# A change to a kernel

A Trainium2 kernel in raw Bass. Each change is traced through the code before it is run; then its result is given, and at the end why.

## The inputs

From the reference program:

~~~python
D_MODEL = 1024
BATCH = 1
SEQ = 256
DEPTH = 1
GRID_W = 64
CTX_LEN = 256
MIX_W = D_MODEL
POOL_W = MIX_W // 2
SSM_W = MIX_W - POOL_W
POOL_WINDOWS = (2, 4, 8, 16)
POOL_GROUPS = len(POOL_WINDOWS)
POOL_GW = POOL_W // POOL_GROUPS
SSM_GROUP = 16
SSM_GROUPS = SSM_W // SSM_GROUP
SSM_STATE = 64
N_EXPERTS = 32
N_EXPERT_GROUPS = 4
EXPERTS_PER_GROUP = N_EXPERTS // N_EXPERT_GROUPS
TOP_K = 2
D_EXPERT = D_MODEL // 2
ROUTE_BLOCK = 128
EPS = 1e-6
DT_MIN = 0.001
DT_MAX = 0.1
N_MOD = 6
kernel_name = "hybrid_pool_s5_moe_prefix_dit"
_drawn_inputs = setup_inputs
def setup_inputs(seed: int = 0) -> dict:
    key = jax.random.key(seed)
    ks = jax.random.split(key, 32)
    nrm = lambda k, shape, s: jax.random.normal(k, shape, jnp.float32) * s
    D = D_MODEL
    G, P, I = SSM_GROUPS, SSM_STATE, SSM_GROUP
    a_im_init = jnp.broadcast_to(math.pi * jnp.arange(P, dtype=jnp.float32), (DEPTH, 2, G, P))
    return {
        "x": nrm(ks[0], (BATCH, SEQ, D), 1.0),
        "c": nrm(ks[1], (BATCH, D), 1.0),
        "ctx": nrm(ks[2], (BATCH, CTX_LEN, D), 1.0),
        "c_ctx": nrm(ks[3], (D,), 1.0),
        "w_mod": nrm(ks[4], (DEPTH, D, N_MOD * D), 0.5 * D ** -0.5),
        "b_mod": nrm(ks[5], (DEPTH, N_MOD * D), 0.02),
        "g_mix": 1.0 + nrm(ks[6], (DEPTH, D), 0.02),
        "g_ffn": 1.0 + nrm(ks[7], (DEPTH, D), 0.02),
        "w_in": nrm(ks[8], (DEPTH, D, MIX_W), D ** -0.5),
        "w_out": nrm(ks[9], (DEPTH, MIX_W, D), MIX_W ** -0.5),
        "w_pool": nrm(ks[10], (DEPTH, POOL_GROUPS, POOL_GW, POOL_GW), POOL_GW ** -0.5),
        "s_pool": 1.0 + nrm(ks[11], (DEPTH, POOL_W), 0.02),
        "ssm_a_re": -0.5 + nrm(ks[12], (DEPTH, 2, G, P), 0.01),
        "ssm_a_im": a_im_init + nrm(ks[13], (DEPTH, 2, G, P), 0.01),
        "ssm_log_dt": jax.random.uniform(ks[14], (DEPTH, 2, G), jnp.float32, math.log(DT_MIN), math.log(DT_MAX)),
        "ssm_b_re": nrm(ks[15], (DEPTH, 2, G, P, I), (2 * I) ** -0.5),
        "ssm_b_im": nrm(ks[16], (DEPTH, 2, G, P, I), (2 * I) ** -0.5),
        "ssm_c_re": nrm(ks[17], (DEPTH, 2, G, I, P), (2 * P) ** -0.5),
        "ssm_c_im": nrm(ks[18], (DEPTH, 2, G, I, P), (2 * P) ** -0.5),
        "ssm_d": nrm(ks[19], (DEPTH, SSM_W), 1.0),
        "w_glu": nrm(ks[20], (DEPTH, SSM_W, SSM_W), SSM_W ** -0.5),
        "b_glu": nrm(ks[21], (DEPTH, SSM_W), 0.02),
        "w_router": nrm(ks[22], (D, N_EXPERTS), D ** -0.5),
        "b_router": nrm(ks[23], (N_EXPERTS,), 0.01),
        "w_gate": nrm(ks[24], (DEPTH, N_EXPERTS, D, D_EXPERT), D ** -0.5),
        "w_up": nrm(ks[25], (DEPTH, N_EXPERTS, D, D_EXPERT), D ** -0.5),
        "w_down": nrm(ks[26], (DEPTH, N_EXPERTS, D_EXPERT, D), D_EXPERT ** -0.5),
        "g_final": 1.0 + nrm(ks[27], (D,), 0.02),
    }
def setup_inputs(seed=0):
    import zlib
    import numpy as np
    out = dict(_drawn_inputs(seed))
    spreads = {}
    factors = {'ctx': 47.864,
     'c_ctx': 29.344,
     'g_mix': 3.061,
     's_pool': 3.651,
     'ssm_a_re': 62.56,
     'ssm_a_im': 19.977,
     'ssm_log_dt': 27.597,
     'ssm_b_re': 24.272,
     'ssm_b_im': 29.68,
     'ssm_c_re': 58.885,
     'ssm_c_im': 23.416,
     'b_glu': 46.817,
     'g_final': 9.646,
     'g_ffn': 4.044}
    for name, (base, spread) in spreads.items():
        noise = np.random.default_rng([zlib.crc32(name.encode()), seed]).standard_normal(out[name].shape)
        drawn = base * np.exp(spread * noise) if base else spread * noise
        out[name] = __import__('jax').numpy.asarray(drawn.astype(out[name].dtype))
    for name, factor in factors.items():
        out[name] = (out[name] * factor).astype(out[name].dtype)
    return out
~~~

## The kernel

This version passes the check below. Parts that the changes do not touch are left out, as marked.

~~~python
import itertools
import math
from contextlib import ExitStack
import numpy as np
import concourse.bass as bass
from concourse import mybir
ALU = mybir.AluOpType
ACT = mybir.ActivationFunctionType
AX = mybir.AxisListType
F32 = mybir.dt.float32
I32 = mybir.dt.int32
P = 128
GRID = 64
WINDOWS = (2, 4, 8, 16)
L = 8
SG = 16
SLOTS = 32
BIG = 65536.0
HUGE = 1e30
EPS = 1e-6
MAGIC = 12582912.0
TWO_PI = 6.283185307179586
PI_A = 6.28125
PI_B = float(np.float32(int((TWO_PI - PI_A) * 2 ** 21) / 2 ** 21))
PI_C = float(np.float32(TWO_PI - PI_A - PI_B))
C_ID, C_UP, C_ONE, C_IOTA, C_STACK, C_COLS = 0, 128, 256, 384, 512, 544
V_C, V_CC, V_GM, V_GF, V_SP, V_D, V_BG, V_B2, V_A = 0, 8, 16, 24, 32, 36, 40, 44, 52
V_COLS = V_A + 3 * 32
def shape_constants():
    k = np.zeros((P, C_COLS), np.float32)
    k[:, C_ID:C_ID + P] = np.eye(P)
    k[:, C_UP:C_UP + P] = np.triu(np.ones((P, P)), 1)
    k[:, C_ONE:C_ONE + P] = 1.0
    k[:, C_IOTA:C_IOTA + 4 * SLOTS] = np.arange(4 * SLOTS) % SLOTS
    k[:, C_STACK:C_STACK + 32] = np.tile(np.eye(32), (4, 1))
    return k
def pooling_matrices():
    t = np.arange(P)
    m = np.zeros((P, len(WINDOWS), P), np.float32)
    for g, w in enumerate(WINDOWS):
        row, at = t // GRID, t % GRID
        lo, hi = np.maximum(at - w // 2, 0), np.minimum(at + w // 2, GRID)
        inside = (row[:, None] == row[None, :]) & (at[:, None] >= lo[None, :]) & (at[:, None] < hi[None, :])
        m[:, g] = inside / (hi - lo)[None, :].astype(np.float32) - np.eye(P)
    return m.reshape(P, -1)
def hybrid_block(nc, x, ctx, w_mod, columns, ssm_bc, b_mod_rows, w_in, w_out, w_pool, w_glu, w_router, b_router,
                 w_gate, w_up, w_down, g_final, consts, pool_consts, out):
    D = x.shape[2]
    KD = D // P
    T = x.shape[1]
    NT = T // P
    NE = w_router.shape[1]
    NGRP = 4
    EPG = NE // NGRP
    F = w_gate.shape[3]
    FC = F // P
    ROOT_D = float(math.isqrt(D))
    NC = T // L
    assert ROOT_D * ROOT_D == D
    DG = 32
    GP = 16
    with ExitStack() as stack:
        def sb(name, floats, dt=F32):
            return stack.enter_context(nc.sbuf_tensor(name, [P, floats], dt))
        sems = {}
        def S(name):
            if name not in sems:
                sems[name] = stack.enter_context(nc.semaphore(name))
            return sems[name]
        wts = sb("wts", 2 * 12288)
        ra = sb("ra", 8192)
        rc = sb("rc", 8192)
        cb = sb("cb", 4096)
        ut = sb("ut", 2048)
        r2 = sb("r2", 2048)
# ... lines 76 to 87 left out
        ps = stack.enter_context(nc.psum_tensor("ps", [P, 8, 512], F32))
# ... lines 89 to 96 left out
        ST = wts[:, 4096:12288].rearrange("p (h d r g m) -> p h d r g m", h=2, d=2, r=2, g=8)
        WBs = wts[:, 12288:16384].rearrange("p (k n) -> p k n", k=KD)
        WBp = wts[:, 16384:20480].rearrange("p (k n) -> p k n", k=KD)
        TT = wts[:, 4096:8192].rearrange("p (t n) -> p t n", t=L)
        E = wts[:, 20480:20992]
# ... lines 102 to 111 left out
        SS = wts[:, 20480:24576]
        HP = ra[:, 2048:4096].rearrange("p (r g c) -> p r g c", r=2, g=DG)
        SA = rc[:, :].rearrange("p (d r g s j) -> p d r g s j", d=2, r=2, g=GP, s=L)
        MO = rc[:, :].rearrange("p (d r g n) -> p d r g n", d=2, r=2, g=GP)
        Br = cb[:, 0:1024].rearrange("p (d r g j) -> p d r g j", d=2, r=2, g=GP)
        CT = cb[:, 1024:2048].rearrange("p (d r g j) -> p d r g j", d=2, r=2, g=GP)
        BC = cb[:, 0:2048]
# ... lines 119 to 123 left out
        KS = cb[:, 2048:3072].rearrange("p (d q s j) -> p d q s j", d=2, q=4, s=L)
        KT = ra[:, 2048:3072].rearrange("p (d n) -> p d n", d=2)
        modrow = mr[:, :].rearrange("p (r n) -> p r n", r=3)
        LP = lam[:, :].rearrange("p (k r g) -> p k r g", k=9, r=2)
        PW = ps[:, 7, :].rearrange("p (d r g s) -> p d r g s", d=2, r=2, g=GP)
        LPv = LP.rearrange("p k r (d g) -> p d r g k", d=2)
        silc = sil[:, :].rearrange("p (k m) -> p k m", k=KD)
        MC = mcol[:, :].rearrange("p (v k q) -> p v k q", v=6, k=KD)
# ... lines 132 to 135 left out
        G = rc[:, 2048:3072].rearrange("p (q t c) -> p q t c", q=4, t=L)
# ... lines 137 to 143 left out
        x2 = rc[:, 6144:8192].rearrange("p (t d) -> p t d", t=NT)
# ... lines 145 to 153 left out
        oS = cb[:, 0:2048].rearrange("p (n d) -> p n d", n=4)
        PT = cb[:, 2592:2848].rearrange("p (t n) -> p t n", t=NT)
        Pm = cb[:, 2848:3104].rearrange("p (t e s) -> p t e s", t=NT, e=4)
        PG = cb[:, 3104:3360].rearrange("p (t e s) -> p t e s", t=NT, e=4)
        rt = cb[:, 2048:4096]
        NCOL = 4 * NE + 4
# ... lines 160 to 168 left out
        def tv(n):
            return vt[:, V_A + 32 * n:V_A + 32 * n + 32] if n <= T_LDT else tmpv[:, n, :]
        brb = rt[:, 0:NE]
        sc = rt[:, 32:96].rearrange("p (t e) -> p t e", t=NT)
# ... lines 173 to 184 left out
        sh2c = aux[:, 16:24]
        cvec = aux[:, 32:64]
        cpart = aux[:, 64:96]
        ctmp = wr[:, KD * NE:].rearrange("p (k e) -> p k e", k=KD)
        Wg = [wts[:, 12288 * b:12288 * b + 4096].rearrange("p (k f) -> p k f", k=KD) for b in range(2)]
        Wu = [wts[:, 12288 * b + 4096:12288 * b + 8192].rearrange("p (k f) -> p k f", k=KD) for b in range(2)]
        Wd = [v.rearrange("p (k d) -> p k d", k=FC)
              for v in (wts[:, 8192:12288], wts[:, 20480:24576], rc[:, 0:4096], rc[:, 4096:8192])]
        TURNS = (0, 1, 4, 5, 2, 3, 10, 11, 6, 7, 12, 13, 8, 9, 14, 15)
        SA_ORDER = ((0, 0), (1, 0), (0, 1), (1, 1))
        KK_BANK = (6, 0)
        S_BANK = (4, 5, 7)
        u_dram = nc.dram_tensor("u_scratch", [P, 2048], F32).ap()
        row_dram = nc.dram_tensor("row_scratch", [2, 2048], F32).ap()
        block = stack.enter_context(nc.Block())
        def gu_load(eng, b, e, half, which="gate up"):
            at = slice(4 * F * half, 4 * F * half + 4 * F)
            for name, dst, src in (("gate", Wg, w_gate), ("up", Wu, w_up)):
                if name in which:
                    eng.dma_start(dst[b].rearrange("p k f -> p (k f)")[:, at],
                                  src[0, e].rearrange("(p k) f -> p (k f)", k=KD)[:, at]).then_inc(S(f"gu_in{b}{half}"), 16)
        def down_load(eng, four, half, which=range(4)):
            at = slice(2 * D * half, 2 * D * half + 2 * D)
            for j in which:
                eng.dma_start(Wd[j].rearrange("p k d -> p (k d)")[:, at],
                              w_down[0, four(j)].rearrange("(p k) d -> p (k d)", k=FC)[:, at]).then_inc(S(f"down_in{half}"), 16)
        def down_load_one(eng, four, f):
            for j in range(4):
                eng.dma_start(Wd[j][:, f, :], w_down[0, four(j)].rearrange("(p k) d -> p k d", k=FC)[:, f, :]).then_inc(S(f"down_one{f}"), 16)
        def u8_load(eng, h, lags):
            for s in lags:
                eng.dma_start(ra[SG * s:SG * (s + 1), 0:2048].rearrange("i (g n) -> i g n", g=8)[:, :, 128 * h:128 * h + 128],
                              u_dram.rearrange("(g i) (w s n) -> w s i g n", g=8, w=2, s=L)[h, s]).then_inc(S(f"u8_in{h}"), 16)
        def store(eng, t, h):
            eng.dma_start(out[0, t * P:(t + 1) * P, 512 * h:512 * (h + 1)],
                          xn2[:, t, 512 * h:512 * (h + 1)]).then_inc(S("out_done"), 16)
        @block.sync
        def _(sp):
# ... lines 223 to 237 left out
            def mod_chunk(r, k):
                n = r * KD + k
                if r == 1:
                    sp.wait_ge(S("mod_used"), {8: 3, 9: 8, 10: 2}.get(n, n - 2))
                sp.dma_start(wm[n % 3], w_mod[0, k * P:(k + 1) * P, 2048 * r:2048 * (r + 1)]).then_inc(S(f"wmod_in{n % 3}"), 16)
            def last_third(j, gate):
                cols = slice(2048 * 2 + D * gate, 2048 * 2 + D * gate + D)
                sp.dma_start(wm2[j].rearrange("p (a n) -> p a n", a=2),
                             w_mod[0, 2 * j * P:2 * (j + 1) * P, cols].rearrange("(a p) n -> p a n", a=2)).then_inc(S(f"wblock_in{j}"), 16)
# ... lines 247 to 277 left out
            sp.wait_ge(S("pool_mm"), 2)
            gu_load(sp, 0, 0, 0, "up")
            for j in range(4):
                sp.wait_ge(S("mod2_used"), 2 * j + 2)
                last_third(j, 1)
            sp.wait_ge(S("y_mm"), 1)
            for t in range(NT):
                sp.dma_start(x2[:, t, :], x[0, t * P:(t + 1) * P]).then_inc(S(f"xres_in{t}"), 16)
            gu_load(sp, 0, 0, 1, "up")
            sp.wait_ge(S("hp_ready"), 1)
            for half in range(2):
                down_load(sp, lambda j: j, half, (1,))
            down_load(sp, lambda j: j, 0, (3,))
            sp.wait_ge(S("glu_mm"), 2)
            gu_load(sp, 1, 1, 0, "up")
            sp.wait_ge(S("mix_pool"), 1)
            for half in range(2):
                down_load(sp, lambda j: j, half, (0,))
            sp.wait_ge(S("mod2_used"), KD + 6)
            gu_load(sp, 0, 0, 0, "gate")
            gu_load(sp, 0, 0, 1, "gate")
            sp.wait_ge(S("mix_mm"), 4)
            gu_load(sp, 1, 1, 0, "gate")
            gu_load(sp, 1, 1, 1)
            sp.wait_ge(S("xa_ready"), 3)
            down_load(sp, lambda j: j, 0, (2,))
            sp.wait_ge(S("outs_started"), 1)
            sp.wait_ge(S("ss2_ready"), NT)
            down_load(sp, lambda j: j, 1, (3,))
            sp.wait_ge(S("h2_rows"), 2 * NT)
            down_load(sp, lambda j: j, 1, (2,))
            def second_two(i):
                for b in range(2):
                    for half in range(2):
                        sp.wait_ge(S("gu_half"), 8 * i + 2 * b + half + 1)
                        gu_load(sp, b, (4 * i + 2 + b) % NE, half)
            def downs(i, half):
                sp.wait_ge(S("down_mm" if half else "down_half"), 4 * i if half else i)
                down_load(sp, lambda j: (4 * i + j) % NE, half)
            def next_two(i):
                for b in range(2):
                    for half in range(2):
                        sp.wait_ge(S("gu_half"), 8 * i + 4 + 2 * b + half + 1)
                        gu_load(sp, b, (4 * i + 4 + b) % NE, half)
            second_two(0)
            next_two(0)
            downs(1, 0)
            downs(1, 1)
            second_two(1)
            next_two(1)
            sp.wait_ge(S("passes_ready"), 1)
            last_four = sp.value_load(pairs[0:1, 0:1], min_val=NE // 4 - 1, max_val=NE - 1)
            with sp.Fori(2, last_four) as i:
                downs(i, 0)
                second_two(i)
                downs(i, 1)
                next_two(i)
            second_two(last_four)
            downs(last_four, 0)
            sp.wait_ge(S("down_mm"), 4 * last_four)
            for f in (2, 3):
                down_load_one(sp, lambda j: (4 * last_four + j) % NE, f)
            for h in range(2):
                sp.wait_ge(S("fin_act"), h + 1)
# ... lines 342 to 346 left out
        def _(gp):
            gp.memset(cb[:, 2048:4096], 0.0).then_inc(S("cb_zero"), 1)
            gp.wait_ge(S("consts_set"), 2)
            for t in range(4):
# ... lines 351 to 355 left out
            def step(ins):
                steps[0] += 1
                ins.then_inc(S("pw_step"), 1)
                gp.wait_ge(S("pw_step"), steps[0])
# ... lines 360 to 381 left out
            for k in range(6):
# ... lines 383 to 397 left out
                step(gp.tensor_copy(pw_im[k][:, 32:64], pi))
            gp.sem_inc(S("pw_ready"), 1)
            gp.wait_ge(S("mo_powers"), 1)
            gp.dma_start(pmat, pool_consts.rearrange("p (g t) -> p g t", g=4)).then_inc(S("pmat_in"), 16)
            gp.dma_start(wrt, w_router.rearrange("(k p) e -> p k e", p=P)).then_inc(S("wr_in"), 16)
            gp.dma_start(ctmp, w_router.rearrange("(p k) e -> p k e", k=KD)).then_inc(S("wr2_in"), 16)
            def mod_bias():
                gp.wait_ge(S("mod2_used"), KD)
                for j in range(2):
                    a = acc[32 * j:32 * j + 1, 512 * j:512 * j + 512]
                    gp.tensor_tensor(a, a, modrow[32 * j:32 * j + 1, 2, :], ALU.add).then_inc(S("mod2_sum"), 1)
                    gp.wait_ge(S("mod2_sum"), j + 1)
# ... lines 410 to 412 left out
            gp.dma_start(brb, b_router.rearrange("(a d) -> a d", a=1).broadcast_to([P, NE])).then_inc(S("br_in"), 16)
            for t in range(NT):
                gp.wait_ge(S("ss2_ready"), t + 1)
                gp.tensor_scalar(ms2[:, t:t + 1], ms2[:, t:t + 1], 1.0 / D, EPS, ALU.mult, ALU.add).then_inc(S("ms2_ready"), 1)
                gp.wait_ge(S("ms2_ready"), t + 1)
                gp.tensor_tensor(rstd2[:, t:t + 1], ms2[:, t:t + 1], mhalf, ALU.pow).then_inc(S("rstd2_ready"), 1)
                if t == NT - 1:
                    gp.wait_ge(S("gate_mm"), 1)
                    gp.wait_ge(S("passes_ready"), 1)
                    gp.memset(oS, 0.0).then_inc(S("zeroed"), 1)
                    gp.memset(PT, 0.0).then_inc(S("zeroed"), 1)
            gp.dma_start(gfb, g_final.rearrange("(a d) -> a d", a=1).broadcast_to([P, D])).then_inc(S("gf_in"), 16)
            for t in range(NT):
                gp.wait_ge(S("ss2_ready"), NT + t + 1)
                gp.tensor_scalar(ms2[:, 2 + t:3 + t], ms2[:, 2 + t:3 + t], float(D * EPS), None, ALU.add).then_inc(S("ms2_ready"), 1)
                gp.wait_ge(S("ms2_ready"), NT + t + 1)
                gp.tensor_tensor(rstd2[:, 2 + t:3 + t], ms2[:, 2 + t:3 + t], mhalf, ALU.pow).then_inc(S("rstd2_ready"), 1)
        @block.tensor
        def _(pe):
            def mod_chunk(r, k, bank):
                n = r * KD + k
                if k == 0:
                    pe.wait_ge(S("bmod_in"), 16)
                    for j in range(4):
                        pe.matmul(ps[32 * j:32 * j + 32, bank, :], ones[32 * j:32 * j + 1, 0:32],
                                  modrow[32 * j:32 * j + 1, r, :], start=True, stop=False)
                w = wm[n % 3] if r else wm0[k]
                if r:
                    pe.wait_ge(S(f"wmod_in{n % 3}"), 16 * ((n - KD) // 3 + 1))
                else:
                    pe.wait_ge(S(f"wblock_in{k}"), 16)
                for j in range(4):
                    mm = pe.matmul(ps[32 * j:32 * j + 32, bank, :], silc[:, k, :], w[:, 512 * j:512 * j + 512],
                                   start=False, stop=(k == KD - 1))
                mm.then_inc(S("mod_used"), 1)
            def mod_turn(r, bank):
                pe.wait_ge(S("modrow"), r + 1)
                for b in range(4):
                    mm = pe.transpose(ps[:, bank, 128 * b:128 * b + 128], modrow[:, r, 128 * b:128 * b + 128], ident)
                mm.then_inc(S("mod_t"), 1)
# ... lines 453 to 467 left out
            def turn_x(k):
                if k >= 2:
                    pe.wait_ge(S("xt_copy"), k - 1)
                for t in range(4):
                    mm = pe.transpose(ps[:, 5 + k % 2, 128 * t:128 * t + 128], xc[:, t, P * k:P * k + P], ident)
                mm.then_inc(S("x_t"), 1)
# ... lines 474 to 519 left out
            def turn_kernels():
                pe.wait_ge(S("ks_ready"), 1)
                for d in range(2):
                    for q in range(4):
                        mm = pe.transpose(ps[:, d, 128 * q:128 * q + 128], KS[:, d, q].rearrange("p s j -> p (s j)"), ident)
                    mm.then_inc(S("kt_t"), 1)
# ... lines 526 to 543 left out
            def u_pool(t, ks):
                for k in ks:
                    mm = pe.matmul(ps[:, t, :], hT[:, k, 256 + P * t:256 + P * t + P], WBp[:, k, :],
                                   start=(k == 0), stop=(k == KD - 1))
                if k == KD - 1:
                    mm.then_inc(S("u_pool_mm"), 1)
# ... lines 550 to 611 left out
            def mix_pool(n, ks=range(4)):
                for k in ks:
                    mm = pe.matmul(ps[:, n, :], cat[:, k, P * (n // 2):P * (n // 2) + P],
                                   wo_pool[:, k, 512 * (n % 2):512 * (n % 2) + 512], start=(k == 0), stop=False)
                return mm
# ... lines 617 to 641 left out
            def scale_product():
                pe.wait_ge(S("mod2_sum"), 2)
                for h in range(2):
                    mm = pe.matmul(ps[:, 6 + h, :], ones, acc[:, 512 * h:512 * h + 512], start=True, stop=True)
                return mm
            def gate_product():
                pe.wait_ge(S("mod2_used"), 2 * KD)
                for h in range(2):
                    j = 2 + h
                    pe.matmul(ps[:, 6 + h, :], ones[32 * j:32 * j + 1, :], modrow[32 * j:32 * j + 1, 2, :], start=True, stop=False)
                    mm = pe.matmul(ps[:, 6 + h, :], ones, acc[:, 512 * j:512 * j + 512], start=False, stop=True)
                return mm
# ... lines 654 to 666 left out
            def start_output(n):
                t = n // 2
                pe.wait_ge(S("x2_ready"), t + 1)
                return pe.matmul(ps[:, n, :], ident, x2[:, t, 512 * (n % 2):512 * (n % 2) + 512], start=True, stop=False,
                                 skip_group_check=True)
            def turn_rows(t, half):
                pe.wait_ge(S("xa_ready"), 1 if t == 0 else 2 + half)
                for k in range(4 * half, 4 * half + 4):
                    mm = pe.transpose(ps[:, 4 + 2 * t + half, 128 * (k % 4):128 * (k % 4) + 128],
                                      hn[t][:, P * k:P * k + P], ident)
                mm.then_inc(S("xa_t"), 1)
            def logits(t):
                for k in range(KD):
                    if t == 0 or k < 4:
                        pe.wait_ge(S("xat_act"), 2 if t == 0 else 3)
                    else:
                        pe.wait_ge(S("xat_dve"), 1)
                    mm = pe.matmul(ps[:, 4 + t, 0:NE], xaT[:, t, k, :], wrt[:, k, :], start=(k == 0), stop=(k == KD - 1))
                mm.then_inc(S("logit_mm"), 1)
            pe.wait_ge(S("wo_ssm_in"), 16)
            for n in range(4):
                for k in range(4):
# ... lines 689 to 692 left out
                    if n == 0 and k == 3:
                        pe.wait_ge(S("a2b_ready"), 1)
                        pe.wait_ge(S("shift_prod"), 1)
                        pe.matmul(ps[:, 6, 0:NE], ones, cpart, start=True, stop=True).then_inc(S("shift_mm"), 1)
                    if n == 3 and k == 1:
                        turn_rows(0, 0)
# ... lines 699 to 707 left out
            start_output(1)
            gate_product().then_inc(S("gate_mm"), 1)
            start_output(2)
            pe.wait_ge(S("score"), 1)
            pe.wait_ge(S("chosen"), 1)
            counts = ps[:, 5, 0:4 * NE]
            pe.matmul(counts[:, 0:2 * NE], upper, msk.rearrange("p t e -> p (t e)"), start=True, stop=False, skip_group_check=True)
            pe.matmul(counts[:, 2 * NE:4 * NE], ones, msk.rearrange("p t e -> p (t e)"), start=False, stop=True,
                      skip_group_check=True).then_inc(S("count_mm"), 1)
            start_output(3).then_inc(S("outs_started"), 1)
            BANKS = (6, 7, 4, 5)
            TILE_ORDER = (0, 2, 1, 3)
            GATHER = (6, 7, 5, 6)
            def gather(r):
                for k in (2 * r, 2 * r + 1):
                    for t in range(NT):
                        o = ps[:, GATHER[r], 256 * (k % 2):256 * (k % 2) + 256].rearrange("p (e t s) -> p t e s", e=4, t=NT)[:, t]
                        mm = pe.matmul(o, h2P[:, t, k, :], Pm[:, t], start=True, stop=True, skip_group_check=True)
                mm.then_inc(S("gather_mm"), 1)
            def scatter(h):
                for t in range(NT):
                    pe.matmul(ps[:, 2 * t + h, :], PT[:, t, :], oS[:, 2 * h + t, :], start=False, stop=False, skip_group_check=True)
            pe.wait_ge(S("g2_ready"), 1)
            pe.wait_ge(S("slots"), 1)
            pe.wait_ge(S("h2_rows"), NT)
            gather(0)
            gather(1)
            def gate_up(i, j):
                b = j % 2
                if j >= 2:
                    pe.wait_ge(S("gu_copy"), 4 * i + j - 1)
                for k in range(KD):
                    if k % 4 == 0:
                        pe.wait_ge(S(f"gu_in{b}{k // 4}"), 64 * i + 32 * (j // 2) + 32)
                    if j == 0 and k == 0:
                        pe.wait_ge(S("out_copy"), 4 * i + 3)
                    if j == 0 and k % 2 == 0:
                        pe.wait_ge(S("xm_ready"), 4 * i + k // 2 + 1)
                    st = xm[:, k, j, :]
                    pe.matmul(ps[0:64, 4 + b, :], st, Wg[b][:, k, :], start=(k == 0), stop=(k == KD - 1))
                    mm = pe.matmul(ps[64:128, 4 + b, :], st, Wu[b][:, k, :], start=(k == 0), stop=(k == KD - 1))
                    if k % 4 == 3:
                        mm.then_inc(S("gu_half"), 1)
                    if j == 0 and k == 3:
                        pe.wait_ge(S("out_copy"), 4 * i + 4)
                        pe.wait_ge(S("h2_rows"), 2 * NT)
                        gather(2)
                        gather(3)
            def turn_hidden(i, j):
                pe.wait_ge(S("gu_copy"), 4 * i + j + 1)
                if j >= 2:
                    pe.wait_ge(S("hid_ready"), 4 * i + j - 1)
                for f in range(FC):
                    mm = pe.transpose(ps[:, 6 + j % 2, P * f:P * f + P], gu[:, j % 2, P * f:P * f + P], ident)
                mm.then_inc(S("hid_turn"), 1)
            def turn_gates(i):
                pe.wait_ge(S("gates"), i + 1)
                pe.wait_ge(S("gu_copy"), 4 * i + 4)
                for t in range(NT):
                    mm = pe.transpose(ps[:, 5, P * t:P * t + P], PG[:, t].rearrange("p e s -> p (e s)"), ident)
                mm.then_inc(S("pt_turn"), 1)
            def down(i, last):
                pe.wait_ge(S("hid_ready"), 4 * i + 4)
                for f in range(FC):
                    if last and f >= 2:
                        pe.wait_ge(S(f"down_one{f}"), 64)
                    elif f % 2 == 0:
                        pe.wait_ge(S(f"down_in{f // 2}"), 64 * i + 64)
                    for n in (TILE_ORDER if last else range(4)):
                        h, t = n // 2, n % 2
                        if f == 0 and n == 3:
                            pe.wait_ge(S("pt_copy"), i + 2)
                        for j in range(4):
                            mm = pe.matmul(ps[32 * j:32 * j + 32, BANKS[n], :], hid[:, j, f, SLOTS * t:SLOTS * t + SLOTS],
                                           Wd[j][:, f, 512 * h:512 * h + 512], start=(f == 0), stop=(f == FC - 1),
                                           skip_group_check=True)
                        if f == 1 and n == 3:
                            mm.then_inc(S("down_half"), 1)
                        if f == FC - 1:
                            mm.then_inc(S("down_mm"), 1)
            def four(i, last):
                gate_up(i, 0)
                gate_up(i, 1)
                turn_hidden(i, 0)
                gate_up(i, 2)
                turn_hidden(i, 1)
                pe.wait_ge(S("out_copy"), 4 * i + 4)
                pe.wait_ge(S("pt_copy"), i + 1)
                scatter(0)
                gate_up(i, 3)
                turn_hidden(i, 2)
                turn_hidden(i, 3)
                scatter(1)
                turn_gates(i)
                down(i, last)
                if not last:
                    pe.wait_ge(S("slots"), i + 2)
                    for r in range(2):
                        pe.wait_ge(S("out_copy"), 4 * i + 5 + r)
                        gather(r)
            four(0, False)
            pe.wait_ge(S("passes_ready"), 1)
            last_four = pe.value_load(pairs[0:1, 0:1], min_val=NE // 4 - 1, max_val=NE - 1)
            with pe.Fori(1, last_four) as i:
                four(i, False)
            four(last_four, True)
            pe.wait_ge(S("pt_copy"), last_four + 2)
            for at, n in enumerate(TILE_ORDER):
                h, t = n // 2, n % 2
                pe.wait_ge(S("out_copy"), 4 * last_four + 5 + at)
                pe.matmul(ps[:, 2 * t + h, :], PT[:, t, :], oS[:, n, :], start=False, stop=True,
                          skip_group_check=True).then_inc(S("y_ready"), 1)
        @block.scalar
        def _(act):
# ... lines 822 to 848 left out
            def copy_st(at):
                n = TURNS[at]
                act.wait_ge(S("sa_t"), at + 1)
                act.copy(ST[:, n // 2 % 2, n // 8, n // 4 % 2, 4 * (n % 2):4 * (n % 2) + 4, :],
                         ps[:, at % 2, :].rearrange("p (g m) -> p g m", g=4)).then_inc(S("st_copy"), 1)
            def copy_xt(k):
                act.wait_ge(S("x_t"), k + 1)
                act.activation(hT[:, k, :], ps[:, 5 + k % 2, :], ACT.Copy, scale=vt[:, V_GM + k:V_GM + k + 1]).then_inc(S("xt_copy"), 1)
# ... lines 857 to 864 left out
            def mod_rows(r, bank):
                act.wait_ge(S("mod_used"), KD * (r + 1))
                act.copy(modrow[:, r, :], ps[:, bank, :]).then_inc(S("modrow"), 1)
            def mod_columns(bank):
                act.wait_ge(S("mod_t"), 1)
                v = ps[:, bank, :].rearrange("p (b j m) -> p j b m", b=4, j=4)
                o = mcol[:, 0:32].rearrange("p (j b q) -> p j b q", j=4, b=4)
                for j in (2, 3):
                    mm = act.activation(o[:, j], v[:, j, :, 0:2], ACT.Identity, bias=ones[:, 0:1])
                mm.then_inc(S("mod_col"), 1)
                for j in (0, 1):
                    mm = act.copy(o[:, j], v[:, j, :, 0:2])
                mm.then_inc(S("mod_col"), 1)
# ... lines 878 to 890 left out
            def u_evacuate(q):
                act.wait_ge(S("u_ssm_mm"), q + 1)
                for h in range(2):
                    mm = act.copy(UTs[:, q // 2, :, q % 2, h, :], ps[:, 4 + q % 2, 256 * h:256 * h + 256].rearrange("p (c s) -> p s c", s=L))
                mm.then_inc(S("u_ssm_ev"), 1)
                if q % 2:
                    act.wait_ge(S("u_ssm_ev"), q + 1)
                    at = slice(1024 * (q // 2), 1024 * (q // 2) + 1024)
                    act.dma_start(u_dram[:, at], ut[:, at]).then_inc(S(f"u_out{q // 2}"), 16)
# ... lines 900 to 920 left out
            def toeplitz(ts):
                for t in ts:
                    if t:
                        act.dma_start(TT[0:SG * t, t, :], KT[SG * (L - 1 - t):SG * (L - 1), 0, :]).then_inc(S("toep_in"), 16)
                    act.dma_start(TT[SG * t:P, t, :], KT[0:SG * (L - t), 1, :]).then_inc(S("toep_in"), 16)
# ... lines 926 to 939 left out
            def up_copy(t):
                act.wait_ge(S("u_pool_mm"), t + 1)
                act.copy(uP[:, t, :], ps[:, t, :]).then_inc(S("uP_copy"), 1)
# ... lines 943 to 965 left out
            def square(t):
                act.wait_ge(S("x2_ready"), t + 1)
                act.activation(ra[:, 4096:5120], x2[:, t, :], ACT.Square, accum_out=ms2[:, t:t + 1]).then_inc(S("ss2_ready"), 1)
            def take_rows(t, half):
                act.wait_ge(S("xa_t"), 2 * t + half + 1)
                act.copy(xaT[:, t, 4 * half:4 * half + 4, :],
                         ps[:, 4 + 2 * t + half, :].rearrange("p (k q) -> p k q", k=4)).then_inc(S("xat_act"), 1)
# ... lines 973 to 979 left out
            act.activation(sc.rearrange("p t e -> p (t e)"), lg.rearrange("p t e -> p (t e)"), ACT.Sigmoid).then_inc(S("score"), 1)
            act.wait_ge(S("gate_mm"), 1)
            act.copy(g2b, ps[:, 6:8, :].rearrange("p a n -> p (a n)")).then_inc(S("g2_ready"), 1)
            GATHER = (6, 7, 5, 6)
            def take_gathered(n, r):
                act.wait_ge(S("gather_mm"), n + r + 1)
                act.copy(xm[:, 2 * r:2 * r + 2], ps[:, GATHER[r], :].rearrange("p (k e s) -> p k e s", k=2, e=4)).then_inc(S("xm_ready"), 1)
            def take_gate_up(i, j):
                act.wait_ge(S("gu_half"), 8 * i + 2 * j + 2)
                act.copy(gu[:, j % 2, :].rearrange("p (f q) -> p q f", f=FC),
                         ps[:, 4 + j % 2, :].rearrange("p (q f) -> p q f", f=FC)).then_inc(S("gu_copy"), 1)
            def silu(i, j):
                act.wait_ge(S("hid_turn"), 4 * i + j + 1)
                act.activation(silg[:, j % 2], ps[:, 6 + j % 2, :].rearrange("p (f n) -> p f n", f=FC)[:, :, 0:2 * SLOTS],
                               ACT.Silu).then_inc(S("silg_ready"), 1)
            def four(i):
                take_gathered(4 * i, 2)
                take_gathered(4 * i, 3)
                take_gate_up(i, 0)
                take_gate_up(i, 1)
                silu(i, 0)
                take_gate_up(i, 2)
                silu(i, 1)
                take_gate_up(i, 3)
                silu(i, 2)
                silu(i, 3)
                act.wait_ge(S("pt_turn"), i + 1)
                act.copy(PT, ps[:, 5, 0:T].rearrange("p (t n) -> p t n", t=NT)).then_inc(S("pt_copy"), 1)
            for r in range(2):
                take_gathered(0, r)
            act.wait_ge(S("zeroed"), 2)
            act.sem_inc(S("pt_copy"), 1)
            four(0)
            for r in range(2):
                take_gathered(4, r)
            act.wait_ge(S("passes_ready"), 1)
            last_four = act.value_load(pairs[0:1, 0:1], min_val=NE // 4 - 1, max_val=NE - 1)
            with act.Fori(1, last_four) as i:
                four(i)
                for r in range(2):
                    take_gathered(4 * i + 4, r)
            four(last_four)
            for t in range(NT):
                act.wait_ge(S("y_ready"), 2 * t + 2)
# ... lines 1024 to 1036 left out
        def _(dve):
            chain = [0]
            def link(ins):
                chain[0] += 1
                ins.then_inc(S("dve_link"), 1)
                dve.wait_ge(S("dve_link"), chain[0])
            def tt(o, a, b, op):
                return dve.tensor_tensor(o, a, b, op)
# ... lines 1045 to 1127 left out
            def take_kernels(d):
                dve.wait_ge(S("kk_mm"), d + 1)
                dve.tensor_copy(KS[:, d].rearrange("p q s j -> p (q s j)"), ps[:, KK_BANK[d], :]).then_inc(S("ks_copy"), 1)
# ... lines 1131 to 1147 left out
            def half(v, h):
                return v.rearrange("p n (x h g) -> p n x h g", x=4, h=2)[:, :, :, h, :]
            def factor(v, h, n):
                return v.rearrange("p (x h g) -> p x h g", x=4, h=2)[:, :, h, :].unsqueeze(1).broadcast_to([P, n, 4, 8])
# ... lines 1152 to 1178 left out
            def pair(v):
                return v.rearrange("p n (r g) -> p n r g", r=2)
# ... lines 1181 to 1209 left out
            def mod_sum(k, gate):
                dve.wait_ge(S(f"wblock_in{k // 2}"), 16 * (gate + 2))
                w = silc[:, k, 0:1]
                src = wm2[k // 2][:, D * (k % 2):D * (k % 2) + D]
                dst = acc[:, D * gate:D * gate + D]
                if k == 0:
                    dve.tensor_scalar(dst, src, w, None, ALU.mult).then_inc(S("mod2_used"), 1)
                else:
                    dve.wait_ge(S("mod2_used"), KD * gate + k)
                    dve.scalar_tensor_tensor(dst, src, w, dst, ALU.mult, ALU.add).then_inc(S("mod2_used"), 1)
# ... lines 1220 to 1245 left out
            def residual(t, at, n):
                tmp = g1x[t][:, at:at + n]
                v = ps[:, 2 * t:2 * t + 2, :].rearrange("p a n -> p (a n)")[:, at:at + n]
                link(tt(tmp, v, g1b[:, at:at + n], ALU.mult))
                return tt(x2[:, t, at:at + n], x2[:, t, at:at + n], tmp, ALU.add)
            def rows(t, half):
                dve.wait_ge(S("rstd2_ready"), t + 1)
                ks = slice(4 * half, 4 * half + 4)
                dve.scalar_tensor_tensor(h2P[:, t, ks].rearrange("p k q -> p q k"), hn[t].rearrange("p (q k) -> p q k", k=KD)[:, :, ks],
                                         rstd2[:, t:t + 1], sh2b.rearrange("p (q k) -> p q k", k=KD)[:, :, ks],
                                         ALU.mult, ALU.add).then_inc(S("h2_rows"), 1)
            def scaled(t, at, n):
                tt(hn[t][:, at:at + n], x2[:, t, at:at + n], A2b[:, at:at + n], ALU.mult).then_inc(S("xa_ready"), 1)
            def logit(t):
                dve.wait_ge(S("rstd2_ready"), t + 1)
                dve.wait_ge(S("shift_copy"), 1)
                dve.wait_ge(S("logit_mm"), t + 1)
                dve.scalar_tensor_tensor(lg[:, t], ps[:, 4 + t, 0:NE], rstd2[:, t:t + 1], cvec, ALU.mult, ALU.add).then_inc(S("logits"), 1)
            dve.wait_ge(S("a2b_ready"), 1)
            dve.wait_ge(S("g1_in"), 16)
            dve.wait_ge(S("mix_mm"), 2)
            dve.wait_ge(S("xres_in0"), 16)
            residual(0, 0, D).then_inc(S("x2_ready"), 1)
            dve.wait_ge(S("x2_ready"), 1)
            scaled(0, 0, D)
            dve.wait_ge(S("mix_mm"), 3)
            dve.wait_ge(S("xres_in1"), 16)
            link(residual(1, 0, 512))
            scaled(1, 0, 512)
            rows(0, 0)
            dve.wait_ge(S("mix_mm"), 4)
            residual(1, 512, 512).then_inc(S("x2_ready"), 1)
            dve.wait_ge(S("x2_ready"), 2)
# ... lines 1279 to 1294 left out
            def first_best(dst, score, rank, n):
                link(dve.tensor_reduce(best, score, AX.X, ALU.max))
                for t in range(NT):
                    ins = dve.scalar_tensor_tensor(dst[:, t], score[:, t], best[:, t:t + 1], rank, ALU.is_equal, ALU.mult)
                link(ins)
                link(dve.tensor_reduce(best, dst, AX.X, ALU.max))
                link(tt(dst, dst, best.unsqueeze(2).broadcast_to([P, NT, n]), ALU.is_equal))
# ... lines 1302 to 1317 left out
            def columns(v, at):
                return v[:, :, at].unsqueeze(3).broadcast_to([P, NT, 4, SLOTS])
            link(dve.tensor_scalar(sel, msk, -BIG, BIG, ALU.mult, ALU.add))
            dve.wait_ge(S("count_mm"), 1)
            link(tt(posx[:, :, 0:NE], sel, ps[:, 5, 0:2 * NE].rearrange("p (t e) -> p t e", t=NT), ALU.add))
            dve.wait_ge(S("gate_mm"), 1)
            dve.sem_inc(S("out_copy"), 4)
            tt(Pm, iota4, columns(posx, slice(0, 4)), ALU.is_equal).then_inc(S("slots"), 1)
            link(dve.tensor_reduce(best[:, 0:1], ps[:, 5, 2 * NE:4 * NE], AX.X, ALU.max))
            link(dve.tensor_scalar(best[:, 1:2], best[:, 0:1], float(SLOTS), None, ALU.is_gt))
            for n in (2, 3):
                link(dve.tensor_scalar(pcount, best[:, 0:1], float(SLOTS * n), None, ALU.is_gt))
                link(tt(best[:, 1:2], best[:, 1:2], pcount, ALU.add))
            dve.tensor_scalar(pairs[:, 0:1], best[:, 1:2], float(NE // 4), float(NE // 4 - 1), ALU.mult, ALU.add).then_inc(S("passes_ready"), 1)
            rows(0, 1)
            rows(1, 1)
# ... lines 1334 to 1338 left out
            link(dve.memset(wx[:, :, 4 * NE:NCOL], 0.0))
            dve.wait_ge(S("passes_ready"), 1)
            last_four = dve.value_load(pairs[0:1, 0:1], min_val=NE // 4 - 1, max_val=NE - 1)
            BANKS = (6, 7, 4, 5)
            def four_slots(i, last):
                tt(PG, iota4, columns(posx, bass.ds(4 * i, 4)), ALU.is_equal).then_inc(S("onehot"), 1)
                if not last:
                    dve.wait_ge(S("gather_mm"), 4 * i + 4)
                    tt(Pm, iota4, columns(posx, bass.ds(4 * i + 4, 4)), ALU.is_equal).then_inc(S("slots"), 1)
                dve.wait_ge(S("onehot"), i + 1)
                tt(PG, PG, columns(wx, bass.ds(4 * i, 4)), ALU.mult).then_inc(S("gates"), 1)
            def four_hidden(i):
                for j in range(4):
                    dve.wait_ge(S("silg_ready"), 4 * i + j + 1)
                    tt(hid[:, j], silg[:, j % 2], ps[:, 6 + j % 2, :].rearrange("p (f n) -> p f n", f=FC)[:, :, 2 * SLOTS:4 * SLOTS],
                       ALU.mult).then_inc(S("hid_ready"), 1)
            def four_out(i, order=range(4)):
                for at, n in enumerate(order):
                    dve.wait_ge(S("down_mm"), 4 * i + at + 1)
                    tt(oS[:, n, :], ps[:, BANKS[n], :], g2b[:, 512 * (n // 2):512 * (n // 2) + 512], ALU.mult).then_inc(S("out_copy"), 1)
            dve.wait_ge(S("g2_ready"), 1)
            with dve.Fori(0, last_four) as i:
# ... lines 1361 to 1377 left out
_AS_THEY_COME = ("x", "ctx", "w_mod", "w_in", "w_out", "w_pool", "w_glu", "w_router", "b_router", "w_gate", "w_up",
                 "w_down", "g_final")
_ORDER = ("x", "ctx", "w_mod", "columns", "ssm_bc", "b_mod_rows", "w_in", "w_out", "w_pool", "w_glu", "w_router",
# ... lines 1381 to 1384 left out
    def by_state(v):
        return v.reshape(2, 16, 2, 64).transpose(2, 3, 0, 1).reshape(P, 32)
# ... lines 1387 to 1399 left out
def kernel(**inputs):
# ... lines 1401 to 1404 left out
    for name, a in lay_out(inputs).items():
        arrays[f"in_{name}"] = a
        args.append(nc.dram_tensor(f"in_{name}", a.shape, mybir.dt.from_np(a.dtype), kind="ExternalInput").ap())
    shape = inputs["x"].shape
    args.append(nc.dram_tensor("out_x", shape, F32, kind="ExternalOutput").ap())
# ... lines 1410 to 1413 left out
~~~

## The check

Each version is built for the chip and then run in the instruction-level simulator with its race detector on. The run must end, and the outputs must be finite and agree with the reference within bounds. A version can fail by a data race, a semaphore race, a deadlock, NaN or inf, wrong values, a read of memory that it has not written, or a refusal by the build. The simulator fills memory that was never written with NaN and refuses most reads of bytes that still belong to an earlier tile.

## Change 1, to the kernel above

~~~diff
--- before.py
+++ after.py
@@ -188,6 +188,7 @@
         ctmp = wr[:, KD * NE:].rearrange("p (k e) -> p k e", k=KD)
         Wg = [wts[:, 12288 * b:12288 * b + 4096].rearrange("p (k f) -> p k f", k=KD) for b in range(2)]
         Wu = [wts[:, 12288 * b + 4096:12288 * b + 8192].rearrange("p (k f) -> p k f", k=KD) for b in range(2)]
+        early = [r2[:, :].rearrange("p (k f) -> p k f", k=KD // 2), cb[:, 0:2048].rearrange("p (k f) -> p k f", k=KD // 2)]
         Wd = [v.rearrange("p (k d) -> p k d", k=FC)
               for v in (wts[:, 8192:12288], wts[:, 20480:24576], rc[:, 0:4096], rc[:, 4096:8192])]
         TURNS = (0, 1, 4, 5, 2, 3, 10, 11, 6, 7, 12, 13, 8, 9, 14, 15)
@@ -203,6 +204,9 @@
                 if name in which:
                     eng.dma_start(dst[b].rearrange("p k f -> p (k f)")[:, at],
                                   src[0, e].rearrange("(p k) f -> p (k f)", k=KD)[:, at]).then_inc(S(f"gu_in{b}{half}"), 16)
+        def early_load(eng, n, w):
+            eng.dma_start(early[n].rearrange("p k f -> p (k f)"),
+                          w[0, 2].rearrange("(p k) f -> p (k f)", k=KD)[:, 0:4 * F]).then_inc(S("gu_early"), 16)
         def down_load(eng, four, half, which=range(4)):
             at = slice(2 * D * half, 2 * D * half + 2 * D)
             for j in which:
@@ -282,7 +286,7 @@
                 last_third(j, 1)
             sp.wait_ge(S("y_mm"), 1)
             for t in range(NT):
-                sp.dma_start(x2[:, t, :], x[0, t * P:(t + 1) * P]).then_inc(S(f"xres_in{t}"), 16)
+                sp.dma_start(x2[:, t, :], x[0, t * P:(t + 1) * P]).then_inc(S("xres_in"), 16)
             gu_load(sp, 0, 0, 1, "up")
             sp.wait_ge(S("hp_ready"), 1)
             for half in range(2):
@@ -296,11 +300,14 @@
             sp.wait_ge(S("mod2_used"), KD + 6)
             gu_load(sp, 0, 0, 0, "gate")
             gu_load(sp, 0, 0, 1, "gate")
+            early_load(sp, 0, w_gate)
             sp.wait_ge(S("mix_mm"), 4)
             gu_load(sp, 1, 1, 0, "gate")
             gu_load(sp, 1, 1, 1)
             sp.wait_ge(S("xa_ready"), 3)
             down_load(sp, lambda j: j, 0, (2,))
+            sp.wait_ge(S("gate_mm"), 1)
+            early_load(sp, 1, w_up)
             sp.wait_ge(S("outs_started"), 1)
             sp.wait_ge(S("ss2_ready"), NT)
             down_load(sp, lambda j: j, 1, (3,))
@@ -319,8 +326,18 @@
                     for half in range(2):
                         sp.wait_ge(S("gu_half"), 8 * i + 4 + 2 * b + half + 1)
                         gu_load(sp, b, (4 * i + 4 + b) % NE, half)
-            second_two(0)
-            next_two(0)
+            sp.wait_ge(S("gu_half"), 1)
+            gu_load(sp, 0, 4, 0)
+            sp.wait_ge(S("gu_half"), 2)
+            gu_load(sp, 0, 2, 1)
+            for half in range(2):
+                sp.wait_ge(S("gu_half"), 3 + half)
+                gu_load(sp, 1, 3, half)
+            sp.wait_ge(S("gu_half"), 6)
+            gu_load(sp, 0, 4, 1)
+            for half in range(2):
+                sp.wait_ge(S("gu_half"), 7 + half)
+                gu_load(sp, 1, 5, half)
             downs(1, 0)
             downs(1, 1)
             second_two(1)
@@ -416,11 +433,7 @@
                 gp.tensor_scalar(ms2[:, t:t + 1], ms2[:, t:t + 1], 1.0 / D, EPS, ALU.mult, ALU.add).then_inc(S("ms2_ready"), 1)
                 gp.wait_ge(S("ms2_ready"), t + 1)
                 gp.tensor_tensor(rstd2[:, t:t + 1], ms2[:, t:t + 1], mhalf, ALU.pow).then_inc(S("rstd2_ready"), 1)
-                if t == NT - 1:
-                    gp.wait_ge(S("gate_mm"), 1)
-                    gp.wait_ge(S("passes_ready"), 1)
-                    gp.memset(oS, 0.0).then_inc(S("zeroed"), 1)
-                    gp.memset(PT, 0.0).then_inc(S("zeroed"), 1)
+            gp.wait_ge(S("gu_half"), 5)
             gp.dma_start(gfb, g_final.rearrange("(a d) -> a d", a=1).broadcast_to([P, D])).then_inc(S("gf_in"), 16)
             for t in range(NT):
                 gp.wait_ge(S("ss2_ready"), NT + t + 1)
@@ -732,20 +745,24 @@
             pe.wait_ge(S("h2_rows"), NT)
             gather(0)
             gather(1)
-            def gate_up(i, j):
+            def gate_up(i, j, early_half=False):
                 b = j % 2
                 if j >= 2:
                     pe.wait_ge(S("gu_copy"), 4 * i + j - 1)
                 for k in range(KD):
-                    if k % 4 == 0:
+                    ahead = early_half and k < 4
+                    if ahead and k == 0:
+                        pe.wait_ge(S("gu_early"), 32)
+                    elif k % 4 == 0:
                         pe.wait_ge(S(f"gu_in{b}{k // 4}"), 64 * i + 32 * (j // 2) + 32)
                     if j == 0 and k == 0:
                         pe.wait_ge(S("out_copy"), 4 * i + 3)
                     if j == 0 and k % 2 == 0:
                         pe.wait_ge(S("xm_ready"), 4 * i + k // 2 + 1)
                     st = xm[:, k, j, :]
-                    pe.matmul(ps[0:64, 4 + b, :], st, Wg[b][:, k, :], start=(k == 0), stop=(k == KD - 1))
-                    mm = pe.matmul(ps[64:128, 4 + b, :], st, Wu[b][:, k, :], start=(k == 0), stop=(k == KD - 1))
+                    gate_k, up_k = (early[0][:, k, :], early[1][:, k, :]) if ahead else (Wg[b][:, k, :], Wu[b][:, k, :])
+                    pe.matmul(ps[0:64, 4 + b, :], st, gate_k, start=(k == 0), stop=(k == KD - 1))
+                    mm = pe.matmul(ps[64:128, 4 + b, :], st, up_k, start=(k == 0), stop=(k == KD - 1))
                     if k % 4 == 3:
                         mm.then_inc(S("gu_half"), 1)
                     if j == 0 and k == 3:
@@ -776,7 +793,7 @@
                     for n in (TILE_ORDER if last else range(4)):
                         h, t = n // 2, n % 2
                         if f == 0 and n == 3:
-                            pe.wait_ge(S("pt_copy"), i + 2)
+                            pe.wait_ge(S("pt_copy"), i + 1)
                         for j in range(4):
                             mm = pe.matmul(ps[32 * j:32 * j + 32, BANKS[n], :], hid[:, j, f, SLOTS * t:SLOTS * t + SLOTS],
                                            Wd[j][:, f, 512 * h:512 * h + 512], start=(f == 0), stop=(f == FC - 1),
@@ -785,19 +802,21 @@
                             mm.then_inc(S("down_half"), 1)
                         if f == FC - 1:
                             mm.then_inc(S("down_mm"), 1)
-            def four(i, last):
+            def four(i, last, first=False):
                 gate_up(i, 0)
                 gate_up(i, 1)
                 turn_hidden(i, 0)
-                gate_up(i, 2)
+                gate_up(i, 2, first)
                 turn_hidden(i, 1)
-                pe.wait_ge(S("out_copy"), 4 * i + 4)
-                pe.wait_ge(S("pt_copy"), i + 1)
-                scatter(0)
+                if not first:
+                    pe.wait_ge(S("out_copy"), 4 * i + 4)
+                    pe.wait_ge(S("pt_copy"), i)
+                    scatter(0)
                 gate_up(i, 3)
                 turn_hidden(i, 2)
                 turn_hidden(i, 3)
-                scatter(1)
+                if not first:
+                    scatter(1)
                 turn_gates(i)
                 down(i, last)
                 if not last:
@@ -805,13 +824,14 @@
                     for r in range(2):
                         pe.wait_ge(S("out_copy"), 4 * i + 5 + r)
                         gather(r)
-            four(0, False)
+            pe.sem_inc(S("gu_in00"), 32)
+            four(0, False, True)
             pe.wait_ge(S("passes_ready"), 1)
             last_four = pe.value_load(pairs[0:1, 0:1], min_val=NE // 4 - 1, max_val=NE - 1)
             with pe.Fori(1, last_four) as i:
                 four(i, False)
             four(last_four, True)
-            pe.wait_ge(S("pt_copy"), last_four + 2)
+            pe.wait_ge(S("pt_copy"), last_four + 1)
             for at, n in enumerate(TILE_ORDER):
                 h, t = n // 2, n % 2
                 pe.wait_ge(S("out_copy"), 4 * last_four + 5 + at)
@@ -1007,8 +1027,6 @@
                 act.copy(PT, ps[:, 5, 0:T].rearrange("p (t n) -> p t n", t=NT)).then_inc(S("pt_copy"), 1)
             for r in range(2):
                 take_gathered(0, r)
-            act.wait_ge(S("zeroed"), 2)
-            act.sem_inc(S("pt_copy"), 1)
             four(0)
             for r in range(2):
                 take_gathered(4, r)
@@ -1264,12 +1282,11 @@
             dve.wait_ge(S("a2b_ready"), 1)
             dve.wait_ge(S("g1_in"), 16)
             dve.wait_ge(S("mix_mm"), 2)
-            dve.wait_ge(S("xres_in0"), 16)
+            dve.wait_ge(S("xres_in"), 16 * NT)
             residual(0, 0, D).then_inc(S("x2_ready"), 1)
             dve.wait_ge(S("x2_ready"), 1)
             scaled(0, 0, D)
             dve.wait_ge(S("mix_mm"), 3)
-            dve.wait_ge(S("xres_in1"), 16)
             link(residual(1, 0, 512))
             scaled(1, 0, 512)
             rows(0, 0)
~~~

### Trace

1. The diff, in order.
 - New views `early[0]` = all 2048 columns of `r2`, and `early[1]` = `cb[:, 0:2048]`, the bytes of `oS`.
 - `early_load` moves expert 2's first half into one view and adds 16 to `gu_early`.
 - The two x loads now share one semaphore, `xres_in`.
 - SP issues the gate early load after `mod2_used >= KD + 6`, and the up early load after `gate_mm >= 1`.
 - `second_two(0)` and `next_two(0)` become a hand-written order on `gu_in00`, `gu_in01`, `gu_in10`, `gu_in11`.
 - GpSimd loses both memsets and two waits; the `gfb` load now waits for `gu_half >= 5`.
 - `gate_up` takes `early_half`. `four` takes `first`, which skips both scatters.
 - The `pt_copy` thresholds drop by one. PE gains `pe.sem_inc(S("gu_in00"), 32)`. ScalarE loses the `zeroed` wait and its `pt_copy` increment.
 - VectorE waits once for `xres_in >= 16 * NT`.

2. Shapes of the early views. KD = 1024/128 = 8 and F = 512, so each view is 4 by 512 = 2048 columns. The source `"(p k) f -> p (k f)"` cut at `0:4 * F` is k = 0..3, as in half 0 of `gu_load`. The matmul reads `early[0][:, k, :]` for k < 4 only, with 512 moving columns in SBUF. The operands are legal and the indices in range.

3. Does `gu_early >= 32` cover both loads? Each adds 16, only two are issued, and 32 is their total. The Trainium skill's DMA page says only the full increment means the data landed, and that two DMAs sharing a semaphore are hazardous for an intermediate threshold. Here the threshold is the total. The same arithmetic closes `xres_in`: 2 loads, 32, one wait before the first residual.

4. Could the up early load overwrite something live in `cb[:, 0:2048]`? The old memset of `oS` waited for `gate_mm` and `passes_ready`; the new load waits for `gate_mm`, and SP has already passed `xa_ready >= 3`, which follows the residuals and scalings. Some views in these bytes are declared in left-out lines; nothing printed reads them between `gate_mm` and `passes_ready`. Afterwards VectorE writes `oS` in `four_out(0)` after `down_mm >= 1`, and that matmul follows `gate_up(0, 2)` in PE order. The skill's TensorE page says MATMULs complete in program order, so the write comes after the read.

5. `r2`'s other views are also undeclared in the printed lines. The new wait before the `gfb` load, `gu_half >= 5`, is reached by the k = 3 matmul of `gate_up(0, 2)`: j = 0 gives 1 and 2, j = 1 gives 3 and 4, then 5. That is the last read of the early halves, which fits `gfb` lying in one of them. It also implies `passes_ready`, since `gate_up(0, 0)` waits for `h2_rows >= 2 * NT` and the last `rows` calls follow it on VectorE. The lost waits cost nothing there.

6. `pt_copy`. Formerly 1 came from ScalarE's increment and 1 from each pass. Now the copy of pass i brings it to i + 1. `down(i)` waits for i + 1; the scatter in pass i >= 1 waits for i, the copy from pass i - 1; the tail waits for `last_four + 1`. Pass 0 formerly scattered zeros, so skipping it leaves banks 0 to 3 unchanged. The first PT copy waits for `pt_turn`, hence `gates`, which VectorE issues after `passes_ready`. All 256 columns of PT are written. These counts agree.

7. Load order and reuse. Half 0 of `Wg[0]` and `Wu[0]` takes expert 4 after `gu_half >= 1`, when `gate_up(0, 0)` has read it; `gate_up(0, 2)` no longer reads it. Half 1 takes expert 2 after 2 and expert 4 after 6. Slot 1 takes expert 3 after 3 and 4, expert 5 after 7 and 8. No wait demands a later count than PE can give, so no cycle appears.

8. Totals at later waits. `gu_in01`: expert 0 gives 32, expert 2 gives 64, expert 4 gives 96, matching thresholds 32, 64, 96. `gu_in00`: expert 0 gives 32, PE's increment gives 32, expert 4 gives 32; pass 1, j = 0 waits for 96, so all three are needed. Pass 1, j = 2 waits for 128, reached with expert 6. Later trips keep that sum.

9. The first wait on `gu_in00` remains. PE executes:
 `pe.sem_inc(S("gu_in00"), 32)`
 `four(0, False, True)`
and `gate_up(0, 0)` at k = 0 waits for `64 * 0 + 32 * 0 + 32` = 32. The increment stands before that wait on the same engine and is worth exactly 32. Can the wait then pass without expert 0's two DMAs? Yes: 0 from the DMAs and 32 from PE meets it, as does 16 + 32 or 32 + 32.

10. Does something else order those DMAs before the matmul? SP issues expert 0's "up" half after `pool_mm` and its "gate" half after `mod2_used >= KD + 6`, and does not wait for either to finish. PE's other waits at that point, `out_copy >= 3` and `xm_ready >= 1`, lead to VectorE, ScalarE and earlier PE work. None of the printed waits passes through the increment of expert 0's "gate" half. Nor is PE's increment placed after it by any printed wait.

11. Consequence. Increments from two sources, DMA completions and PE, feed one semaphore, and PE's alone meets the wait for 32. In simulated time the loads, issued well earlier, have probably landed, so values would likely be right; the detector judges ordering. The weight read is also unordered with the DMA write, so a data race is the same fault's other face. The ambiguous wait comes first, ahead of the matmul that reads the weights.

12. Weighing. The early buffers, the `gu_half` reuse and the `pt_copy` shift close on printed lines, apart from undeclared views of `r2` and `cb`. The PE increment ahead of the first `gu_in00` wait is present on every schedule. The expected first failure is a semaphore race on `gu_in00`, with a data race on the first half of `Wg[0]` and `Wu[0]` as the alternative report.

Verdict before the run: it fails with a semaphore race (chance of passing: 9 in 100).

### Result

The version failed with a data race.

~~~text
RaceCondition: Single-core race (core 0)
READ(wts) without proper synchronization with prior op WRITE(wts) that updates gu_in00 to 32, but this READ only waited on gu_in00 >= 16. The prior op is SDMA packets on HWDGE queue of SP (qSPDynamicHW) engines 0,1,2,3,4,5,6,7,8,9,10,11,12,13,14,15 (#64 on engine 0).
Prior Instruction I-148 :  SP DMACopy wait:S[mod2_used]>=14 out=[dt.float32@wts_set:[[24576, 128], [1, 2048]]] in=[dt.float32@in_w_gate_set:[[4096, 128], [1, 2048]]] queue=qSPDynamicHW mode=Copy oob_is_err=True cce_op=AluOpType.bypass single_packet=False ant_dge_precooked=True  update:S[gu_in00]+=16
Current Instruction I-1479 :  PE Matmult wait:S[xm_ready]>=1 out=[dt.float32@ps_set+2048:[[4096, 64], [1, 512]]] in=[dt.float32@wts_set:[[24576, 128], [1, 512]], dt.float32@ra_set+2048:[[8192, 128], [1, 64]]] start_tensor_calc=True stop_tensor_calc=False tile_size=(128, 64) tile_position=(0, 0) 
~~~

## Trying a fix

Steps 9 to 11 found this. I-148 is expert 0's gate load, behind `mod2_used` >= 14 and bringing `gu_in00` to 32; I-1479 is the first matmul of `gate_up(0, 0)`, credited with only 16. PE's early 32 must come after that wait, yet before pass 1 waits for 96.

~~~diff
--- before.py
+++ after.py
@@ -825,6 +825,6 @@
                         pe.wait_ge(S("out_copy"), 4 * i + 5 + r)
                         gather(r)
+            four(0, False, True)
             pe.sem_inc(S("gu_in00"), 32)
-            four(0, False, True)
             pe.wait_ge(S("passes_ready"), 1)
             last_four = pe.value_load(pairs[0:1, 0:1], min_val=NE // 4 - 1, max_val=NE - 1)
~~~

The wait for 32 now has only expert 0's two DMAs behind it. Expert 4's loads wait for `gu_half` >= 1, so they follow it too. Pass 1 needs 96, the whole of 32 + 32 + 32, so the order of PE's increment against expert 4 does not matter; expert 6 comes after that wait. The remaining risk is a hidden fault in the bytes of `r2` or `cb`, whose other views are not all printed. Chance of passing: 85 in 100.

The patched version passed the check.

The run confirms that moving the increment behind pass 0 is enough, and no second fault showed; the patched version was not run on a chip. The patch cures the fault and gives up no part of the change and no printed overlap. "PE's early 32 must come after that wait" is too strong: by the counts, leaving the line and making pass 0's first wait 64 would also need every DMA increment (not run).

## Why change 1 failed

Before the change only the "up" and "gate" loads, 16 each, could meet the first wait for 32, and that protected the read. The deciding rule is in the code's counts and the Trainium skill's DMA page: only the full increment shows that the data landed, so a wait must need all of it from the DMAs, unless another wait orders the read. How the checker arrives at its 16 is not printed. A chip could read stale weights whenever the load is late (not run).

The trace in hindsight. Steps 9 and 10 found the line, the arithmetic and the missing order. Step 11 went wrong in the ranking: "The ambiguous wait comes first, ahead of the matmul that reads the weights." It assumed, without support, that a wait met by the wrong increments is reported as such.

The printed code holds the data race. PE's increment precedes PE's own wait on the same engine, and no printed line clears `gu_in00`. What the line takes away is the order between the DMA into `Wg[0]` and the matmul reading it, an access to memory that nothing orders. Step 11 named that only as "the same fault's other face".

The patched version still mixes PE's and the DMAs' increments on `gu_in00`, and it passes. Mixing alone was therefore not what the checker rejected. By the counts, no later wait on `gu_in00` can be met by part of the increments: pass 1 needs all 96, and its next wait needs all 128. The recounts in steps 6, 7 and 8 hold.

To carry over. When a change adds an engine's own increment to keep a DMA semaphore's totals in step, recompute every wait that comes after it. A wait that the added increment can meet without the DMA leaves the read behind it unordered with the load, unless another wait orders them, and an unordered read is a data race.
